# A change to a kernel

A Trainium2 kernel in raw Bass. Each change is traced through the code before it is run; then its result is given, and at the end why.

## The inputs

From the reference program:

~~~python
D_MODEL = 1024
BATCH = 1
SEQ = 256
DEPTH = 2
DEC_BATCH = 8
DEC_SEQ = 1
PAST_LEN = 2048
PAGE_SIZE = 128
N_RET_LAYERS = (DEPTH + 1) // 2
N_HG_LAYERS = DEPTH // 2
RET_HEADS = 4
RET_DK = D_MODEL // RET_HEADS
RET_DV = 2 * D_MODEL // RET_HEADS
RET_QK = RET_HEADS * RET_DK
RET_V = RET_HEADS * RET_DV
HG_EXPAND = 128
HG_HEADS = D_MODEL // HG_EXPAND
HG_DK = HG_EXPAND
HG_DV = D_MODEL // HG_HEADS
HG_W = HG_HEADS * HG_DK
D_FF = 2816
N_EXPERTS = 8
TOP_K = 2
D_FF_EXPERT = 3584
CHUNK = 64
ROPE_THETA = 10000.0
NORM_EPS = 1e-6
GN_EPS = 1e-5
kernel_name = "retnet_hgrn2_hybrid_moe_step"
F32 = jnp.float32
_drawn_inputs = setup_inputs
def setup_inputs(seed: int = 0) -> dict:
    key = jax.random.key(seed)
    ks = jax.random.split(key, 24)
    nrm = lambda k, shape, s: jax.random.normal(k, shape, F32) * s
    d = D_MODEL
    return {
        "x_prompt": nrm(ks[0], (BATCH, SEQ, d), 1.0),
        "x_sample": nrm(ks[1], (DEC_BATCH, DEC_SEQ, d), 1.0),
        "state_retention": nrm(ks[2], (N_RET_LAYERS, DEC_BATCH, RET_HEADS, RET_DK, RET_DV), 0.1),
        "state_hgrn": nrm(ks[3], (N_HG_LAYERS, DEC_BATCH, HG_HEADS, HG_DK, HG_DV), 0.5),
        "norm_mix_g": 1.0 + nrm(ks[4], (DEPTH, d), 0.02),
        "norm_ffn_g": 1.0 + nrm(ks[5], (DEPTH, d), 0.02),
        "final_norm_g": 1.0 + nrm(ks[6], (d,), 0.02),
        "ret_w_in": nrm(ks[7], (N_RET_LAYERS, d, 2 * RET_QK + 2 * RET_V), d ** -0.5),
        "ret_gn_g": 1.0 + nrm(ks[8], (N_RET_LAYERS, RET_V), 0.02),
        "ret_w_out": nrm(ks[9], (N_RET_LAYERS, RET_V, d), RET_V ** -0.5),
        "hg_w_in": nrm(ks[10], (N_HG_LAYERS, d, 4 * HG_W), d ** -0.5),
        "hg_lb_param": 1.0 + nrm(ks[11], (DEPTH, HG_W), 0.1),
        "hg_norm_g": 1.0 + nrm(ks[12], (N_HG_LAYERS, HG_HEADS * HG_DV), 0.02),
        "hg_w_out": nrm(ks[13], (N_HG_LAYERS, HG_HEADS * HG_DV, d), (HG_HEADS * HG_DV) ** -0.5),
        "ffn_w_gate": nrm(ks[14], (N_RET_LAYERS, d, D_FF), d ** -0.5),
        "ffn_w_up": nrm(ks[15], (N_RET_LAYERS, d, D_FF), d ** -0.5),
        "ffn_w_down": nrm(ks[16], (N_RET_LAYERS, D_FF, d), D_FF ** -0.5),
        "moe_router": nrm(ks[17], (N_HG_LAYERS, d, N_EXPERTS), d ** -0.5),
        "moe_w_gate": nrm(ks[18], (N_HG_LAYERS, N_EXPERTS, d, D_FF_EXPERT), d ** -0.5),
        "moe_w_up": nrm(ks[19], (N_HG_LAYERS, N_EXPERTS, d, D_FF_EXPERT), d ** -0.5),
        "moe_w_down": nrm(ks[20], (N_HG_LAYERS, N_EXPERTS, D_FF_EXPERT, d), D_FF_EXPERT ** -0.5),
    }
def setup_inputs(seed=0):
    import zlib
    import numpy as np
    out = dict(_drawn_inputs(seed))
    spreads = {}
    factors = {}
    for name, (base, spread) in spreads.items():
        noise = np.random.default_rng([zlib.crc32(name.encode()), seed]).standard_normal(out[name].shape)
        drawn = base * np.exp(spread * noise) if base else spread * noise
        out[name] = __import__('jax').numpy.asarray(drawn.astype(out[name].dtype))
    for name, factor in factors.items():
        out[name] = (out[name] * factor).astype(out[name].dtype)
    return out
~~~

## The kernel

This version passes the check below. Parts that the changes do not touch are left out, as marked.

~~~python
from contextlib import ExitStack
import numpy as np
import concourse.bass as bass
from concourse import mybir
ALU = mybir.AluOpType
ACT = mybir.ActivationFunctionType
F32 = mybir.dt.float32
F32R = mybir.dt.float32r
I32 = mybir.dt.int32
U32 = mybir.dt.uint32
AX = mybir.AxisListType
P = 128
D = 1024
KD = D // P
NP_ = 256
NS = 8
NT = NP_ + NS
PAST = 2048
RH, RDK, RDV = 4, 256, 512
# ... lines 20 to 22 left out
NE, FE = 8, 3584
C = 96
ROUNDS = -(-NT // C)
# ... lines 26 to 28 left out
PIECE = 4096
RING = 7
DRING = 3
N_SLOT = 3
HI_SLOT = 4
MOE_SLOT = (0, 3, 5, 6, 1, 2, 4, RING)
MRING = len(MOE_SLOT)
FPL = 4
UNITS = 6
# ... lines 38 to 41 left out
EXPERT = tuple((kind, h, z) for h in range(2) for kind in ("g", "u") for z in range(4)) + \
    tuple(("d", h, z) for h in range(2) for z in range(4))
EP = len(EXPERT)
GROUP_PIECES = 4
# ... lines 46 to 52 stand in the diff
NCONST = _at
FIRST = CONST["cos"][0]
def constants():
    c = np.zeros((P, NCONST), np.float32)
    def put(name, v):
        a, b = CONST[name]
        c[:v.shape[0], a:b] = v.reshape(v.shape[0], -1)
    f = np.float32
    half = RDK // 2
    inv = np.power(f(10000.0), -np.arange(half, dtype=f) / f(half)).astype(f)
    pos = np.concatenate([np.arange(NP_), PAST + np.zeros(NS)]).astype(f)
# ... lines 64 to 75 left out
    for st in range(2):
        for h in range(RH):
            do[:, st, h] = np.exp((NP_ - 1 - st * P - np.arange(P)) * lg[h]) * scale
    put("dout", do.astype(f))
    sel = np.zeros((P, NS), f)
# ... lines 81 to 83 left out
    put("osel", sel)
    put("ident", np.eye(P, dtype=f))
    put("mean_d", np.full((P, P), 1.0 / D, f))
    put("mean_gn", np.full((P, P), 1.0 / RDV, f))
    put("ones", np.ones((P, P), f))
# ... lines 89 to 100 stand in the diff
    va = np.ones((P, 3), f)
    va[NS:, 2] = 0
    put("valid", va)
    put("reset", np.broadcast_to((np.arange(NP_) % CHUNK != 0), (P, NP_)).astype(f))
    lv = np.zeros((P, 7, P), f)
# ... lines 106 to 108 left out
    put("lvl", lv)
    put("place", 1 + np.arange(P) % 32)
    put("eps", np.broadcast_to(np.array([NEPS, GEPS]), (P, 2)).astype(f))
    return c
GAMMA = [float(np.float32(1.0 - 2.0 ** (-5 - h))) for h in range(RH)]
GAIN = (0, 16, 8)
GAIN3 = 24
VEC = {"mix": 0, "ffn": 16, "gn": 32, "hgn": 48, "lb": 56}
NVEC = 72
QK_TILES = [[2 * h, 2 * h + 1, 8 + 2 * h, 9 + 2 * h] for h in range(RH)]
# ... lines 119 to 124 stand in the diff
    return [h for h in range(RH) if TURN_TILE[h] == t]
HG_STEP = (0, 1, 2, 3, 5, 6, 8, 9, 10, 11)
HG_LEVEL = (None, 8, 7, 0, 1, 2, 3, 4, 5, 6)
HG_TILE = [("hi", i) for i in range(8)] + [("hg", i) for i in range(8)]
# ... lines 129 to 131 left out
def fills():
    order = []
    add = order.append
# ... lines 135 to 149 left out
    def retention_fills(t):
# ... lines 151 to 166 left out
        for p in pairs_after(t):
            if p % 4 == 0:
                add((("orow", p // 4), 3))
            for u in (2 * p, 2 * p + 1):
# ... lines 171 to 183 stand in the diff
    for i in range(FT):
        tile("fg", i)
        tile("fu", i)
    for i in range(8):
# ... lines 188 to 234 left out
def hybrid_step(nc, ins, outs):
    FILL, BANKS = fills()
    with ExitStack() as ctx:
        def sb(name, shape, dt=F32, scope=ctx):
            return scope.enter_context(nc.sbuf_tensor(name, shape, dt))
        def sem(name):
            return ctx.enter_context(nc.semaphore(name))
        cst = sb("cst", [P, NCONST])
        vec = sb("vec", [P, NVEC])
        lbt = sb("lbt", [P, 8, 8])
        small = sb("small", [P, 320])
        with ExitStack() as mixers:
            ring = sb("ring", [P, RING * PIECE], scope=mixers)
            x_mem = sb("xT", [P, KD * NT], scope=mixers)
            arena = sb("arena", [P, 14256], scope=mixers)
            h_mem = sb("hT", [P, KD * NT], scope=mixers)
            std = sb("std", [P, NT], scope=mixers)
            rstd = sb("rstd", [P, NT], scope=mixers)
# ... lines 253 to 276 left out
        ps = ctx.enter_context(nc.psum_tensor("ps", [P, 8, 512], F32))
        def piece(s):
            return ring[:, s * PIECE:(s + 1) * PIECE]
        def cc(name):
            a, b = CONST[name]
            return cst[:, a:b]
        ident, ones = cc("ident"), cc("ones")
        cos, sin = cc("cos"), cc("sin")
        dmask = cc("dmask").rearrange("p (h t) -> p h t", h=RH)
# ... lines 286 to 292 stand in the diff
            n = int(np.prod(shape))
            v = tensor[:, a:a + n]
            if len(shape) == 2:
                return v.rearrange("p (a b) -> p a b", a=shape[0])
            if len(shape) == 3:
                return v.rearrange("p (a b c) -> p a b c", a=shape[0], b=shape[1])
            return v
        xT = part(x_mem, 0, KD, NT)
        hT = part(h_mem, 0, KD, NT)
        scratch = (HI_SLOT + 1) * PIECE
        n_hi = part(n_hi_mem, 0, KD, NT)
        n_lo = part(n_lo_mem, 0, KD, NT)
        o_hi = part(o_hi_mem, 0, 16, NT)
        o_lo = part(o_lo_mem, 0, 16, NT)
        oH_hi = part(o_hi_mem, 0, KD, NT)
        oH_lo = n_hi
        x_in = part(arena, 0, 3, D)
        vrow = part(arena, 3 * D, P)
        qT = part(arena, 0, 8, NT)
        kT = part(arena, 2112, 8, NT)
        v_tok = part(arena, 4224, 2, 2048)
# ... lines 314 to 322 stand in the diff
        o_rows = part(ring, scratch + UNITS * 1024 + 1024, RDV)
        spare = N_SLOT * PIECE + KD * NT
        q_pad = part(ring, spare, 2, 16, 32)
        prob = part(ring, spare + 1024, 384)
        kdec = part(ring, spare + 1408, 2, 256)
# ... lines 328 to 330 left out
        h_hi = part(h_parts, 0, KD, NT)
        h_lo = part(h_parts, KD * NT, KD, NT)
# ... lines 333 to 353 left out
        zeros = part(ring, scratch + 7168, 1, D)
        osq = part(arena, 0, 8, NT)
        table_mark = part(small, 318, 2)
        std8 = arena[:, 13568:13568 + NT]
        rstd8 = arena[:, 13568 + NT:13568 + 2 * NT]
# ... lines 359 to 427 left out
        s_c2 = sem("further_constants_loaded")
# ... lines 429 to 454 left out
        hid_hi_ok = sem("hidden_high")
        hid_ok = sem("hidden_low")
        fw_hi_ok = sem("dense_weights_high")
# ... lines 458 to 464 stand in the diff
        sq_bias_ok = sem("half_mean_square_ready")
        std_tok_ok = sem("token_std_ready")
        e_in = sem("softmax_shifted")
        fin_in = sem("combined")
        s_store = sem("ret_state_stored")
        unit_s = [sem(f"unit_state_in{j}") for j in range(UNITS)]
        unit_pe = sem("pair_multiplied")
        unit_decayed = sem("unit_decayed")
        unit_out = [sem(f"unit_stored{j}") for j in range(UNITS)]
        sq_ok = sem("o_squares")
        r8_ok = sem("row_rstd_ready")
        o_ok = sem("o_ready")
# ... lines 477 to 502 left out
        zero_ok = sem("zeros_ready")
        zero_stored = sem("zeros_stored")
# ... lines 505 to 517 left out
        def bank(name, parts=P):
            return ps[0:parts, FILL[name][0], :]
        def filled(eng, name):
            b, k = FILL[name]
            eng.wait_ge(bank_full[b], k + 1)
        def frees(ins, name):
            ins.then_inc(bank_free[FILL[name][0]], 1)
        def freed(eng, name):
            b, k = FILL[name]
            eng.wait_ge(bank_free[b], k + 1)
        rwi = ins["ret_w_in"][0].rearrange("(k p) n -> p k n", p=P)
        rwo = ins["ret_w_out"][0].rearrange("(k p) n -> p k n", p=P)
# ... lines 530 to 558 left out
        LAST_READ = {0: ("hg", 7), 1: ("hw", 3), 2: ("hw", 7), N_SLOT: ("hg", 7), HI_SLOT: ("hw", 7)}
        where, need, got = {}, {}, [0] * DRING
        for n, (name, loads) in enumerate(dense):
# ... lines 562 to 564 left out
        blocks = []
        for h in range(RH):
            for j, i in enumerate(QK_TILES[h]):
                blocks.append((("qk", i), ("rwq", h), 2048 * (j // 2), 256, 8, P * (j % 2), 0, 8, 0))
            for n in range(4):
# ... lines 570 to 578 stand in the diff
            blocks.append((("fu", i), ("fgu", i // 2), 2048, 256, 8, P * (i % 2), 0, 8, 0))
        for a in range(4):
            for kh in range(2):
                for q in range(2):
                    for k0, k1 in ((0, 6), (6, 11)):
                        blocks.append((("fd", 2 * a + q), ("fd", 2 * a + kh), 0, 256, 11, P * q, k0, k1, 11 * kh))
        F1 = len(blocks)
        for a, kind in enumerate(("hf", "hq", "hi", "hg")):
            for i in range(8):
                blocks.append(((kind, i), ("hwi", 2 * a + i // 4), 0, 512, 8, P * (i % 4), 0, 8, 0))
        for i in range(8):
            blocks.append((("hw", i), ("hwo", i // 4), 0, 512, 8, P * (i % 4), 0, 8, 0))
# ... lines 591 to 595 left out
        def consumed(eng, n):
            if block_closes(n):
                filled(eng, blocks[n][0])
            else:
                eng.wait_ge(fw_used, sum(not block_closes(m) for m in range(n + 1)))
        def blocks_of(name):
            return [n for n in range(NB) if blocks[n][0] == name]
        def block_view(memory, n):
            _, _, off, w, nk, col, k0, k1, _ = blocks[n]
# ... lines 605 to 613 left out
        def block_closes(n):
            return blocks[n][7] + blocks[n][8] == DEPTH.get(blocks[n][0][0], KD)
# ... lines 616 to 647 left out
        def _(sp):
            sp.wait_ge(s_x, 32)
            for n, (name, loads) in enumerate(dense):
# ... lines 651 to 658 left out
                if n == 2:
                    sp.dma_start(cst[:, a:b], ins["consts"][:, a:b]).then_inc(s_c2, 16)
# ... lines 661 to 708 left out
            last = sp.value_load(last_visit[0:1, 0:1], min_val=NE - 1, max_val=ROUNDS * NE - 1)
            sp.wait_ge(w_used, last * EP + (2 * MRING + 3))
            sp.dma_start(marks[0:1, 0:16], ins["consts"][0:1, 0:16]).then_inc(w_seen, 16)
            sp.wait_ge(y_store, last * 32 + 64)
# ... lines 713 to 720 left out
        def _(pool):
            nc.gpsimd.memset(ring[:, spare:spare + 1024], 0.0).then_inc(pad_zero, 1)
            def load_state(u):
                b, h = unit_of(u)
                j = u % UNITS
                if u >= UNITS:
                    pool.wait_ge(unit_out[j], 16 * (u // UNITS))
# ... lines 728 to 732 left out
            for p_ in range(PAIRS):
                for u in (2 * p_, 2 * p_ + 1):
                    b, h = unit_of(u)
                    freed(pool, ("vb", u))
                    pool.dma_start(ret_out[b, h], unit[:, u % UNITS, :].rearrange("p (k e) -> p k e", k=2))\
                        .then_inc(unit_out[u % UNITS], 16)
                for u in (2 * p_ + 4, 2 * p_ + 5):
                    if UNITS <= u < NS * RH:
                        load_state(u)
            for h in range(UNITS):
# ... lines 743 to 748 stand in the diff
            nz = YROWS // P
            pool.dma_start(y_scr[:, :].rearrange("(t p) d -> p t d", p=P),
                           zeros.to_broadcast([P, nz, D])).then_inc(zero_stored, 16)
# ... lines 752 to 787 left out
        def _(act):
            A = nc.scalar
            steps = [0]
            def link(i):
                steps[0] += 1
                i.then_inc(act_step, 1)
                act.wait_ge(act_step, steps[0])
# ... lines 795 to 803 left out
            def gain_high(n, hi, k):
                A.activation(hi[:, k, :], xT[:, k, :], ACT.Copy, scale=vec[:, GAIN[n] + k:GAIN[n] + k + 1])\
                    .then_inc(h_hi_ok, 1)
            def square(n, c):
                A.activation(sq_at[n][:, 2 * c:2 * c + 2, :], xT[:, 2 * c:2 * c + 2, :], ACT.Square).then_inc(squares, 1)
            def root(n):
                filled(act, ("ms", n))
                frees(A.activation(std[:, :], bank(("ms", n))[:, 0:NT], ACT.Sqrt, bias=eps_n), ("ms", n))
            def high_part(n):
                if blocks[n][1] == ("rwq", 0) and blocks[n][2] == 0:
                    act.wait_ge(first_arrived, 16)
                else:
                    act.wait_ge(arrived[where[blocks[n][1]]], need[blocks[n][1]])
                if n >= FPL:
                    consumed(act, n - FPL)
                A.copy(block_hi(n), block_raw(n)).then_inc(fw_hi_ok, 1)
            def ahead(name):
# ... lines 821 to 826 stand in the diff
                frees(A.copy(xT[:, 4 * (j % 2):4 * (j % 2) + 4, P:2 * P],
                             bank(("xt", j)).rearrange("p (a t) -> p a t", a=4)), ("xt", j))
                for i in (0, 4, 5, 2) if j == 2 else (1, 3):
                    freed(act, ("xt", i))
                if j == 3:
                    high_part(0)
                for k in range(4 * (j % 2), 4 * (j % 2) + 4):
                    gain_high(0, n_hi, k)
            for c in range(4):
                square(0, c)
            for n in range(1, FPL):
# ... lines 838 to 843 stand in the diff
                    i = 4 * h + j - 4
                    ahead(("v", i))
                else:
                    ahead(("g", j))
                    freed(act, ("g", j))
                    A.activation(gT[:, j, :], gT[:, j, :], ACT.Silu).then_inc(g_silu, 1)
# ... lines 850 to 852 left out
                if h and j == 1:
                    act.wait_ge(s_c2, 16)
# ... lines 855 to 866 left out
                if h and j == 4:
                    act.wait_ge(s_store, 16 * g) if g else None
# ... lines 869 to 872 left out
                    act.dma_start(ret_pout[g], s_out.rearrange("p (k e) -> p k e", k=2)).then_inc(s_store, 16)
                for p_ in pairs_after(t):
                    hd = p_ // 4
                    if p_ % 4 == 3:
                        filled(act, ("orow", hd))
                        if hd:
                            filled(act, ("sot", hd - 1))
                        frees(A.copy(o_rows, bank(("orow", hd))), ("orow", hd))
                    else:
                        act.wait_ge(unit_pe, 3 * hd + p_ % 4 + 1)
# ... lines 883 to 910 stand in the diff
                if n == F0:
                    root(1)
                if kind == "fg":
                    freed(act, ("fg", i))
                    A.activation(sg[:, i % 2, :], sg[:, i % 2, :], ACT.Silu).then_inc(gs_ok, 1)
                if kind == "fu":
                    act.wait_ge(hid_full, i + 1)
                    A.copy(hid_hi[:, i, :], hid[:, i % 2, :]).then_inc(hid_hi_ok, 1)
                if kind == "fd" and block_closes(n) and i == 2:
# ... lines 920 to 966 left out
            for t in range(16):
# ... lines 968 to 1000 left out
                if t == 12:
# ... lines 1002 to 1007 left out
                    for j in range(2):
                        freed(act, ("ho", 2 * j))
                        freed(act, ("ho", 2 * j + 1))
                        A.activation(osq[:, 4 * j:4 * j + 4, :], oH[:, 4 * j:4 * j + 4, :], ACT.Square).then_inc(sq_ok, 1)
# ... lines 1012 to 1022 left out
            for h in range(HH):
                freed(act, ("hrs", h))
                A.copy(oH_hi[:, h, :], oH[:, h, :]).then_inc(o_hi_ok, 1)
# ... lines 1026 to 1056 left out
            with act.Fori(0, rounds) as r:
                for e in range(NE):
# ... lines 1059 to 1062 left out
                    for q in range(2):
                        A.copy(y_out[64 * q:64 * q + 32], ps[64 * q + 32:64 * q + 64, b:b + TG, :]).then_inc(y_half_ok, 1)
# ... lines 1065 to 1068 left out
                    for h in range(2):
# ... lines 1070 to 1072 left out
                        A.activation(act_g, ps[:, b:b + TG, 0:GW], ACT.Silu).then_inc(gate_ok, 1)
            A.activation(red3[:, 0:1], eps_n, ACT.Sqrt)
            act.wait_ge(w_used, rounds * (NE * EP) + 1)
            for t in range(TG):
                A.copy(y_hi[:, t, :], ps[:, moe_bank(NE - 1, 4) + t, :]).then_inc(last_hi_ok, 1)
            for t in range(3):
                m = P if t < 2 else NS
                act.wait_ge(fin_in, t + 1)
                A.activation(squares_at[t][0:m], yf[0:m, t, :], ACT.Square, accum_out=fsum[0:m, t:t + 1]).then_inc(fin_sq, 1)
# ... lines 1082 to 1085 left out
            act.wait_ge(s_store, 16 * RH)
# ... lines 1087 to 1089 left out
            for s_ in range(UNITS):
                act.wait_ge(unit_out[s_], 16 * len(range(s_, NS * RH, UNITS)))
        @block.vector
        def _(dve):
            V = nc.vector
            steps = [0]
            def link(i):
                steps[0] += 1
                i.then_inc(dve_step, 1)
                dve.wait_ge(dve_step, steps[0])
# ... lines 1100 to 1113 left out
            def bounds():
                link(V.tensor_tensor(lbt[:, 0, :], a0, a1, ALU.max))
                link(V.tensor_tensor(lbt[:, 1, :], a0, lbt[:, 0, :], ALU.subtract))
                V.tensor_tensor(lbt[:, 2, :], a1, lbt[:, 0, :], ALU.subtract).then_inc(lb_in, 1)
# ... lines 1118 to 1126 left out
            def gain_low(n, hi, lo, k):
                dve.wait_ge(h_hi_ok, 8 * n + k + 1)
                V.scalar_tensor_tensor(out=lo[:, k, :], in0=xT[:, k, :], scalar=vec[:, GAIN[n] + k:GAIN[n] + k + 1],
                                       in1=hi[:, k, :].bitcast(F32), op0=ALU.mult, op1=ALU.subtract).then_inc(h_ready, 1)
# ... lines 1131 to 1136 left out
            def low_part(n):
                dve.wait_ge(fw_hi_ok, n + 1)
                V.tensor_tensor(block_lo(n), block_raw(n), block_hi(n).bitcast(F32), ALU.subtract).then_inc(fw_lo_ok, 1)
            def ahead(name):
                for n in blocks_of(name):
                    if n + FPL < NB:
                        low_part(n + FPL)
# ... lines 1144 to 1182 left out
            def pad_q(h):
# ... lines 1184 to 1186 left out
                if h >= 2:
                    filled(dve, ("orow", h - 2))
                for k in range(2):
                    i = V.tensor_scalar(q_pad[:, h % 2, 8 * k:8 * k + 8, 0].rearrange("p (c r) -> p c r", c=2),
# ... lines 1191 to 1199 stand in the diff
                g = h - 1
                if t == 1:
                    ahead(("qk", QK_TILES[0][0]))
                    row_scale(0)
                    dve.wait_ge(s_rot, 16)
                    for tab in (cos, sin):
                        i = V.tensor_tensor(tab, tab, rstd[:, :], ALU.mult)
                    link(i)
# ... lines 1208 to 1221 left out
                if h < RH and j >= 4:
# ... lines 1223 to 1226 left out
                    V.tensor_tensor(tmpT[:, i % 2, 0:NP_], bank(("v", i))[:, 0:NP_], rstd[:, 0:NP_], ALU.mult)
                    frees(V.tensor_tensor(v_smp[:, i, :], bank(("v", i))[:, NP_:NT], rstd[:, NP_:NT], ALU.mult), ("v", i))
                    ahead(("v", i))
                    if j > 4:
                        v_rows(4 * h + j - 5)
                if h == RH:
                    if j == 5:
# ... lines 1234 to 1241 stand in the diff
                    frees(V.tensor_tensor(oT[:, 4 * h:4 * h + 4, NP_:NT], v_smp[:, 4 * h:4 * h + 4, :],
                                          bank(("kq", h))[:, 0:NS].unsqueeze(1).to_broadcast([P, 4, NS]), ALU.mult),
                          ("kq", h))
                if h and j == 0:
                    v_rows(4 * h - 1)
                    dve.wait_ge(s_c2, 16)
# ... lines 1248 to 1251 left out
                    V.tensor_tensor(prob[:, 0:256], s[:, 0:256], dmask[:, g, :], ALU.mult)
                    frees(V.tensor_tensor(prob[:, 256:384], s[:, 256:384], dmask[:, g, 0:P], ALU.mult), ("sc", g))
                for p_ in pairs_after(t - 1):
                    update(2 * p_)
                    update(2 * p_ + 1)
                for hd in turns_after(t):
                    filled(dve, ("sot", hd))
                    freed(dve, ("kq", hd))
# ... lines 1260 to 1296 stand in the diff
            for n in range(F0, F1):
                kind, i = blocks[n][0]
                if n == F0:
                    low_part(n + FPL)
# ... lines 1301 to 1417 left out
            def gate(h):
                return V.scalar_tensor_tensor(out=oH[:, h, :], in0=oH[:, h, :],
                                              scalar=vec[:, VEC["hgn"] + h:VEC["hgn"] + h + 1],
                                              in1=hgt[:, h, :], op0=ALU.mult, op1=ALU.mult)
            def head_scaled(h):
                filled(dve, ("hrs", h))
                frees(V.tensor_tensor(oH[:, h, :], oH[:, h, :], bank(("hrs", h))[:, 0:NT], ALU.mult), ("hrs", h))
# ... lines 1425 to 1435 left out
            for t in range(16):
# ... lines 1437 to 1460 left out
                if t == 13:
                    dve.wait_ge(sq_ok, RH + 2)
# ... lines 1463 to 1469 left out
                if t == 13:
                    freed(dve, ("hvar", 0))
                    V.reciprocal(rstd8, std8).then_inc(r8_ok, 1)
            for h in range(HH):
                dve.wait_ge(o_hi_ok, RH + h + 1)
                V.tensor_tensor(oH_lo[:, h, :], oH[:, h, :], oH_hi[:, h, :].bitcast(F32), ALU.subtract).then_inc(o_ok, 1)
# ... lines 1476 to 1479 left out
            V.tensor_tensor(w_pad[:, :, 0:8], w_rt,
                            vec[:, GAIN3:GAIN3 + 8].unsqueeze(2).to_broadcast([P, 8, 8]), ALU.mult).then_inc(rt_ok, 1)
# ... lines 1482 to 1523 left out
            V.tensor_tensor(top2, m8[:, :, 0:2], m8[:, :, 0:1].to_broadcast([P, 3, 2]), ALU.subtract).then_inc(e_in, 1)
# ... lines 1525 to 1576 left out
            V.tensor_copy(pos_wide, pos_slot.unsqueeze(2).to_broadcast([P, 3, P])).then_inc(last_pos_ok, 1)
            dve.wait_ge(route_ok, 1)
            rounds = dve.value_load(nri[0:1, 0:1], min_val=1, max_val=ROUNDS)
            with dve.Fori(0, rounds) as r:
                for e in range(NE):
                    i = r * NE + e
                    b = moe_bank(e - 1, 4)
                    for q in range(2):
                        z = slice(64 * q, 64 * q + 32)
                        dve.wait_ge(y_half_ok, i * 2 + (q + 1))
                        V.tensor_tensor(y_out[z], ps[z, b:b + TG, :], y_out[z], ALU.add).then_inc(y_ok, 1)
                    for h in range(2):
# ... lines 1589 to 1591 left out
                        V.tensor_tensor(act_g, act_g, ps[:, b:b + TG, 0:GW], ALU.mult).then_inc(mult_ok, 1)
# ... lines 1593 to 1597 left out
                    if e == 0:
                        dve.wait_ge(last_pos_full, r + 1)
                        for t in range(TG):
                            V.tensor_scalar(last_sel[:, t, :], ps[:, POS_BANK, 0:NT], 32.0 * t, cc("place"),
                                            ALU.subtract, ALU.is_equal).then_inc(last_sel_ok, 1)
# ... lines 1603 to 1632 left out
        def _(pe):
            def claim(name):
                b, k = FILL[name]
                if k:
                    pe.wait_ge(bank_free[b], k)
            def close(ins, name):
                ins.then_inc(bank_full[FILL[name][0]], 1)
            def keep_busy(last, *columns):
                freed(pe, last)
                for n in columns:
                    mm(bank(last)[:, 0:n], ident, cst[:, 0:n])
            def mm(out, lhsT, rhs, first=True, last=True):
                return nc.tensor.matmul(out, lhsT, rhs, start=first, stop=last)
# ... lines 1646 to 1658 left out
            close(i, ("xt", 4))
            pe.wait_ge(s_v, 80)
            close(nc.tensor.transpose(bank(("xt", 5))[:, 0:NVEC], vrow[0:NVEC, :], ident[0:NVEC, 0:NVEC]), ("xt", 5))
            turn_x(1)
            turn_x(3)
            def mean_square(n):
                claim(("ms", n))
                for k in range(KD):
                    if k % 2 == 0:
# ... lines 1668 to 1674 stand in the diff
                    claim(name)
                pe.wait_ge(fw_hi_ok, n + 1)
                for k in range(k0, k1):
                    kk = base + k
                    if ready:
# ... lines 1680 to 1685 stand in the diff
                if block_closes(n):
                    close(i, name)
                else:
                    i.then_inc(fw_used, 1)
            def normed(n_norm):
                return lambda k: pe.wait_ge(h_ready, 8 * n_norm + k + 1)
            def project(name, n_norm=None):
                for n in blocks_of(name):
                    product(n, n_hi, n_lo, None if n_norm is None else normed(n_norm))
# ... lines 1695 to 1739 left out
            def sample_kq(h):
                pe.wait_ge(k_smp_ok, h + 1)
                pe.wait_ge(s_c2, 16)
# ... lines 1743 to 1746 left out
            def sample_pair(p_):
# ... lines 1748 to 1751 left out
                for c in range(2):
                    u = 2 * p_ + c
                    pe.wait_ge(unit_s[u % UNITS], 16 * (u // UNITS + 1))
# ... lines 1755 to 1764 left out
                for c in range(2):
                    u = 2 * p_ + c
                    claim(("vb", u))
                    for e in range(4):
                        col = v_smp[:, 4 * h + e, 2 * r + c:2 * r + c + 1].to_broadcast([P, P])
                        i = nc.tensor.transpose(bank(("vb", u))[:, P * e:P * e + P], col, ident)
                    close(i, ("vb", u))
            def sample_turn(h):
                freed(pe, ("orow", h))
                claim(("sot", h))
                for e in range(4):
# ... lines 1776 to 1781 stand in the diff
                    project(("qk", QK_TILES[h][j]), 0 if t == 0 else None)
                    if t == 0:
                        mean_square(0)
# ... lines 1785 to 1799 left out
                    to_tokens(tmpT[:, i % 2, :], ("v", i), ("vtr", i), False)
                if h < RH and j == 7:
                    sample_kq(h)
                for p_ in pairs_after(t):
# ... lines 1804 to 1843 stand in the diff
            for a, kind in enumerate(("hf", "hq")):
                for i in range(8):
                    project((kind, i), 2 if a + i == 0 else None)
                    if a + i == 0:
                        mean_square(2)
            def rows_of_i(t):
# ... lines 1850 to 1852 left out
                claim(("itr", h))
# ... lines 1854 to 1941 left out
            def head_squares():
                claim(("hvar", 0))
                for h in range(HH):
                    pe.wait_ge(sq_ok, RH + 1 + h // 4)
# ... lines 1946 to 1948 left out
            for t in range(16):
# ... lines 1950 to 1957 left out
                    attention_product(p)
                if t == 12:
                    head_outputs()
# ... lines 1961 to 1970 stand in the diff
                    pe.wait_ge(rt_ok, 1)
                    claim(("lg", 0))
                i = mm(bank(("lg", 0), 32)[:, 0:NT], w_pad[:, k, :], xT[:, k, :], k == 0, k == 7)
                if k == 7:
                    close(i, ("lg", 0))
                for t in range(3):
                    m = P if t < 2 else NS
                    name = ("tok", t, k // 4)
                    if k % 4 == 0:
                        claim(name)
# ... lines 1981 to 1983 left out
            for i in range(8):
                for n in blocks_of(("hw", i)):
                    product(n, oH_hi, oH_lo, (lambda k: pe.wait_ge(o_ok, RH + k + 1)) if i == 0 else None)
# ... lines 1987 to 2026 left out
            last = pe.value_load(last_visit[0:1, 0:1], min_val=NE - 1, max_val=ROUNDS * NE - 1)
# ... lines 2028 to 2073 left out
            pe.wait_ge(mult_ok, last * 2 + 3)
# ... lines 2075 to 2092 left out
def kernel(**inputs):
# ... lines 2094 to 2098 left out
    ins = {n: nc.dram_tensor("in_" + n, a.shape, mybir.dt.from_np(a.dtype), kind="ExternalInput").ap()
# ... lines 2100 to 2104 left out
~~~

## The check

Each version is built for the chip and then run in the instruction-level simulator with its race detector on. The run must end, and the outputs must be finite and agree with the reference within bounds. A version can fail by a data race, a semaphore race, a deadlock, NaN or inf, wrong values, a read of memory that it has not written, or a refusal by the build. The simulator fills memory that was never written with NaN and refuses most reads of bytes that still belong to an earlier tile.

## Change 1, to the kernel above

~~~diff
--- before.py
+++ after.py
@@ -46,7 +46,7 @@
 CONST = {}
 _at = 0
 for _n, _w in (("ident", P), ("mean_d", P), ("eps", 2),
-               ("cos", NT), ("sin", NT), ("dmask", RH * 256), ("dout", 2 * RH), ("osel", NS), ("mean_gn", P), ("ones", P), ("col_gn", 64), ("col_hg", 64), ("hsel", NS), ("rowsel", 8 * P),
+               ("cos", NT), ("sin", NT), ("dmask", RH * 256), ("dout", 2 * RH), ("osel", NS), ("mean_gn", P), ("ones", P), ("col_gn", 64), ("col_hg", 64), ("hsel", NS), ("work", 4 * NT),
                ("ltri", P), ("slot", C), ("exp8", 8), ("valid", 3), ("reset", NP_), ("lvl", 7 * P), ("place", 1)):
     CONST[_n] = (_at, _at + _w)
     _at += _w
@@ -89,12 +89,9 @@
     put("col_gn", np.broadcast_to(np.eye(2, 32) / RDV, (P, 2, 32)).astype(f))
     put("col_hg", np.broadcast_to(np.eye(2, 32) / P, (P, 2, 32)).astype(f))
     hs = np.zeros((P, NS), f)
-    rs = np.zeros((P, 8, P), f)
     for j in range(8):
         hs[32 * (j % 4) + j // 4, j] = 1
-        rs[32 * (j % 4) + j // 4, j] = 1
     put("hsel", hs)
-    put("rowsel", rs)
     put("ltri", (s < t).astype(f))
     put("slot", np.broadcast_to(np.arange(1, C + 1), (P, C)).astype(f))
     put("exp8", np.broadcast_to(np.arange(8), (P, 8)).astype(f))
@@ -119,6 +116,13 @@
 PAIRS = NS * RH // 2
 PAIR_TILE = [8 + 12 * p // 5 for p in range(PAIRS)]
 TURN_TILE = [PAIR_TILE[4 * h + 3] + 2 for h in range(RH)]
+NORM_TILE = {}
+for _h, _tiles in enumerate(((18, 19, 21, 22), (27, 29, 30, 33), (37, 38, 39, 40))):
+    for _kind, _t in zip(("mup", "mu", "vap", "var"), _tiles):
+        NORM_TILE[(_kind, _h)] = _t
+NORM_BANK = {("mup", 0): 4, ("mu", 2): 4, ("var", 2): 4, ("mup", 3): 4, ("vap", 3): 4, ("mu", 3): 6, ("var", 3): 6}
+def norms_after(t, *kinds):
+    return [(kind, h) for kind, h in NORM_TILE if NORM_TILE[(kind, h)] == t and kind in kinds]
 def pairs_after(t):
     return [p for p in range(PAIRS) if PAIR_TILE[p] == t]
 def turns_after(t):
@@ -171,13 +175,12 @@
                 add((("vb", u), 6 + u % 2))
         for g in turns_after(t):
             add((("sot", g), 5))
+        for name in norms_after(t, "mup", "mu", "vap", "var"):
+            add((name, NORM_BANK.get(name, 5)))
     for t in range(8 * RH + 16):
         retention_fills(t)
-    for h in range(RH):
-        add((("mu", h), (4, 5, 7, 6)[h]))
-    add((("var", 0), 4))
-    for h in range(RH):
-        add((("rs", h), (5, 6, 7, 4)[h]))
+    for kind in ("mup", "mu", "vap", "var"):
+        add(((kind, RH - 1), NORM_BANK[(kind, RH - 1)]))
     for i in range(8):
         tile("wo", i)
     add((("ms", 1), 7))
@@ -286,7 +289,7 @@
         dout = cc("dout").rearrange("p (s h) -> p s h", s=2)
         col_gn = cc("col_gn").rearrange("p (h m) -> p h m", h=2)
         col_hg = cc("col_hg").rearrange("p (h m) -> p h m", h=2)
-        rowsel = cc("rowsel").rearrange("p (h m) -> p h m", h=8)
+        hsel = cc("hsel")
         lvl = cc("lvl").bitcast(I32).rearrange("p (l m) -> p l m", l=7)
         eps_n, eps_g = cc("eps")[:, 0:1], cc("eps")[:, 1:2]
         def part(tensor, a, *shape):
@@ -314,9 +317,8 @@
         gT = part(arena, 4224, 16, NT)
         oT = part(arena, 8448, 16, NT)
         rot = part(arena, 12672, 4, NT)
-        sqg = [part(arena, 12672, 4, NT), part(arena, 13728, 2, NT), part(ring, scratch + UNITS * 1024, 2, NT)]
-        def square_of(h, e):
-            return sqg[1 + e // 2][:, e % 2, :] if h % 2 else sqg[0][:, e, :]
+        o_sq = cc("work").rearrange("p (e t) -> p e t", e=4)
+        group_std = part(ring, (HI_SLOT + 1) * PIECE + 7680, NT)
         tmpT = part(arena, 13728, 2, NT)
         unit = part(ring, scratch, UNITS, 1024)
         s_out = part(ring, scratch + UNITS * 1024, 1024)
@@ -458,7 +460,8 @@
         fw_lo_ok = sem("dense_weights_low")
         fw_used = sem("dense_weights_used")
         o_hi_ok = sem("o_high")
-        sq_summed = sem("squares_summed")
+        scaled_ok = sem("group_scaled")
+        gated_ok = sem("group_gated")
         rt_ok = sem("router_times_gain")
         h_tok_ok = sem("normed_rows_ready")
         sq_tok_ok = sem("token_squares")
@@ -570,9 +573,11 @@
                 blocks.append((("v", 4 * h + n), ("rwv", h), 0, 512, 8, P * n, 0, 8, 0))
         for i in range(16):
             blocks.append((("g", i), ("rwg", i // 4), 0, 512, 8, P * (i % 4), 0, 8, 0))
-        for i in range(8):
-            for k in (0, 8):
-                blocks.append((("wo", i), ("rwo", i // 2), 0, 256, 16, P * (i % 2), k, k + 8, 0))
+        W0 = len(blocks)
+        for i, k0, k1 in [(i, k0, k0 + 6) for i in range(4) for k0 in (0, 6)] + \
+                [(0, 12, 16), (1, 12, 16), (2, 12, 16), (4, 0, 8), (3, 12, 16), (4, 8, 16)] + \
+                [(i, k0, k0 + 8) for i in range(5, 8) for k0 in (0, 8)]:
+            blocks.append((("wo", i), ("rwo", i // 2), 0, 256, 16, P * (i % 2), k0, k1, 0))
         F0 = len(blocks)
         for i in range(FT):
             blocks.append((("fg", i), ("fgu", i // 2), 0, 256, 8, P * (i % 2), 0, 8, 0))
@@ -743,6 +748,7 @@
                 pool.wait_ge(unit_out[h], 16 * len(range(h, NS * RH, UNITS)))
             pool.wait_ge(s_store, 16 * RH)
             filled(pool, ("sot", RH - 1))
+            pool.wait_ge(scaled_ok, RH)
             nc.gpsimd.memset(hq_pad, 0.0).then_inc(hq_zero, 1)
             nc.gpsimd.memset(zeros, 0.0).then_inc(zero_ok, 1)
             pool.wait_ge(zero_ok, 1)
@@ -821,6 +827,19 @@
                 for n in blocks_of(name):
                     if n + FPL < NB:
                         high_part(n + FPL)
+            def norm_part(kind, h):
+                filled(act, (kind, h))
+                frees(A.copy(std[:, :], bank((kind, h))[:, 0:NT]), (kind, h))
+            def norm_square(h):
+                freed(act, ("mu", h))
+                A.activation(o_sq, oT[:, 4 * h:4 * h + 4, :], ACT.Square).then_inc(sq_ok, 1)
+            def norm_root(h):
+                filled(act, ("var", h))
+                if h:
+                    act.wait_ge(scaled_ok, h)
+                frees(A.activation(group_std, bank(("var", h))[:, 0:NT], ACT.Sqrt, bias=eps_g), ("var", h))
+            def head_high(h):
+                A.copy(o_hi[:, 4 * h:4 * h + 4, :], oT[:, 4 * h:4 * h + 4, :]).then_inc(o_hi_ok, 1)
             act.wait_ge(s_c, 16)
             for j in (2, 3):
                 filled(act, ("xt", j))
@@ -838,6 +857,8 @@
                 high_part(n)
             for t in range(8 * RH + 16):
                 h, j = min(t // 8, RH), t % 8 if t < 8 * RH else t - 8 * RH
+                for _, hd in norms_after(t - 1, "mu"):
+                    norm_square(hd)
                 if h < RH and j < 4:
                     ahead(("qk", QK_TILES[h][j]))
                 elif h < RH:
@@ -883,28 +904,33 @@
                     for u in (2 * p_, 2 * p_ + 1):
                         S = unit[:, u % UNITS, :]
                         A.activation(S, S, ACT.Copy, scale=GAMMA[hd]).then_inc(unit_decayed, 1)
-            for h in range(RH):
-                freed(act, ("mu", h))
-                if h == 1:
-                    act.wait_ge(s_store, 16 * RH)
-                if h > 1:
-                    act.wait_ge(sq_summed, h - 1)
-                if h % 2:
-                    A.activation(sqg[1], oT[:, 4 * h:4 * h + 2, :], ACT.Square)
-                    A.activation(sqg[2], oT[:, 4 * h + 2:4 * h + 4, :], ACT.Square).then_inc(sq_ok, 1)
-                else:
-                    A.activation(sqg[0], oT[:, 4 * h:4 * h + 4, :], ACT.Square).then_inc(sq_ok, 1)
-            filled(act, ("var", 0))
-            frees(A.activation(std[:, :], bank(("var", 0))[:, 0:NT], ACT.Sqrt, bias=eps_g), ("var", 0))
-            for h in range(RH):
-                freed(act, ("rs", h))
-                A.copy(o_hi[:, 4 * h:4 * h + 4, :], oT[:, 4 * h:4 * h + 4, :]).then_inc(o_hi_ok, 1)
-            for i in range(8):
-                ahead(("wo", i))
-                freed(act, ("wo", i))
-                gain_high(1, h_hi, i)
-                if i % 2:
-                    square(1, i // 2)
+                for kind, hd in norms_after(t, "mup", "vap", "var"):
+                    if kind == "var":
+                        norm_root(hd)
+                    else:
+                        norm_part(kind, hd)
+                if h == RH and j in (5, 9, 13):
+                    act.wait_ge(gated_ok, j // 4)
+                    head_high(j // 4 - 1)
+            last = RH - 1
+            norm_part("mup", last)
+            for n in range(W0, F0):
+                if n == W0 + 2:
+                    norm_part("vap", last)
+                    norm_root(last)
+                if n == W0 + 4:
+                    act.wait_ge(scaled_ok, RH)
+                    head_high(last)
+                high_part(n + FPL)
+                if n == W0:
+                    norm_square(last)
+                    A.activation(table_mark[:, 0:1], eps_n, ACT.Sqrt)
+                if block_closes(n):
+                    i = blocks[n][0][1]
+                    freed(act, ("wo", i))
+                    gain_high(1, h_hi, i)
+                    if i % 2:
+                        square(1, i // 2)
             for n in range(F0, F1):
                 kind, i = blocks[n][0]
                 high_part(n + FPL)
@@ -1191,9 +1217,31 @@
                                         qT[:, 2 * h + k, NP_:NT].rearrange("p (r c) -> p c r", c=2), GAMMA[h], None,
                                         ALU.mult)
                 i.then_inc(q_pad_ok, 1)
-            def gate_gain(j):
+            def o_head(h):
+                return oT[:, 4 * h:4 * h + 4, :]
+            def gate(j):
                 dve.wait_ge(g_silu, j + 1)
-                V.tensor_scalar(gT[:, j, :], gT[:, j, :], vec[:, VEC["gn"] + j:VEC["gn"] + j + 1], None, ALU.mult)
+                gain = vec[:, VEC["gn"] + j:VEC["gn"] + j + 1]
+                if j < 4 * RH - 4:
+                    i = V.scalar_tensor_tensor(out=oT[:, j, :], in0=oT[:, j, :], scalar=gain, in1=gT[:, j, :],
+                                               op0=ALU.mult, op1=ALU.mult)
+                else:
+                    i = V.tensor_scalar(gT[:, j, :], gT[:, j, :], gain, None, ALU.mult)
+                if j % 4 == 3:
+                    i.then_inc(gated_ok, 1)
+            def centred(h):
+                filled(dve, ("mu", h))
+                frees(V.tensor_tensor(o_head(h), o_head(h), bank(("mu", h))[:, 0:NT].unsqueeze(1).to_broadcast([P, 4, NT]),
+                                      ALU.subtract), ("mu", h))
+            def normalized(h):
+                freed(dve, ("var", h))
+                link(V.reciprocal(group_std, group_std))
+                V.tensor_tensor(o_head(h), o_head(h), group_std.unsqueeze(1).to_broadcast([P, 4, NT]), ALU.mult)\
+                    .then_inc(scaled_ok, 1)
+            def head_low(h):
+                dve.wait_ge(o_hi_ok, h + 1)
+                V.tensor_tensor(o_lo[:, 4 * h:4 * h + 4, :], o_head(h), o_hi[:, 4 * h:4 * h + 4, :].bitcast(F32),
+                                ALU.subtract).then_inc(o_ok, 1)
             rotated = [0]
             for t in range(8 * RH + 16):
                 h, j = min(t // 8, RH), t % 8 if t < 8 * RH else t - 8 * RH
@@ -1234,8 +1282,14 @@
                         filled(dve, ("st", 3, 1))
                     scaled(gT[:, j, :], ("g", j))
                     ahead(("g", j))
-                    if j:
-                        gate_gain(j - 1)
+                for _, hd in norms_after(t - 1, "var"):
+                    normalized(hd)
+                if h == RH and j:
+                    if j % 4 == 1 and j < 4 * RH - 4:
+                        dve.wait_ge(scaled_ok, j // 4 + 1)
+                    gate(j - 1)
+                if h == RH and j in (6, 10, 14):
+                    head_low(j // 4 - 1)
                 if h < RH and j == 7:
                     freed(dve, ("v", 4 * h + 3))
                     filled(dve, ("kq", h))
@@ -1260,37 +1314,33 @@
                     o = oT[:, 4 * hd:4 * hd + 4, NP_:NT]
                     frees(V.tensor_tensor(o, o, bank(("sot", hd))[:, 0:32].rearrange("p (a b) -> p a b", a=4), ALU.add),
                           ("sot", hd))
-            gate_gain(15)
-            def o_head(h):
-                return oT[:, 4 * h:4 * h + 4, :]
-            for h in range(RH):
-                filled(dve, ("mu", h))
-                frees(V.tensor_tensor(o_head(h), o_head(h),
-                                      bank(("mu", h))[:, 0:NT].unsqueeze(1).to_broadcast([P, 4, NT]),
-                                      ALU.subtract), ("mu", h))
-            for h in range(RH):
-                dve.wait_ge(sq_ok, h + 1)
-                V.tensor_tensor(o_head(h), o_head(h), gT[:, 4 * h:4 * h + 4, :], ALU.mult)
-            freed(dve, ("var", 0))
-            V.reciprocal(rstd[:, :], std[:, :]).then_inc(r8_ok, 1)
-            for h in range(RH + 1):
-                if h < RH:
-                    filled(dve, ("rs", h))
-                    frees(V.tensor_tensor(o_head(h), o_head(h),
-                                          bank(("rs", h))[:, 0:NT].unsqueeze(1).to_broadcast([P, 4, NT]),
-                                          ALU.mult), ("rs", h))
-                if h:
-                    dve.wait_ge(o_hi_ok, h)
-                    V.tensor_tensor(o_lo[:, 4 * h - 4:4 * h, :], o_head(h - 1), o_hi[:, 4 * h - 4:4 * h, :].bitcast(F32),
-                                    ALU.subtract).then_inc(o_ok, 1)
-            for i in range(9):
-                if i < 8:
+                for _, hd in norms_after(t, "mu"):
+                    centred(hd)
+            gate(4 * RH - 1)
+            last = RH - 1
+            centred(last)
+            pending = []
+            for n in range(W0, F0):
+                i = blocks[n][0][1]
+                if n == W0 + 1:
+                    dve.wait_ge(gated_ok, RH)
+                    dve.wait_ge(sq_ok, RH)
+                    link(V.tensor_tensor(o_head(last), o_head(last), gT[:, 4 * last:4 * last + 4, :], ALU.mult))
+                if n == W0 + 2:
+                    normalized(last)
+                if n == W0 + 4:
+                    head_low(last)
+                if block_closes(n):
                     filled(dve, ("wo", i))
                     frees(V.tensor_tensor(xT[:, i, :], xT[:, i, :], bank(("wo", i))[:, 0:NT], ALU.add), ("wo", i))
-                    ahead(("wo", i))
-                if i:
-                    freed(dve, ("wo", i - 1))
-                    gain_low(1, h_hi, h_lo, i - 1)
+                low_part(n + FPL)
+                if block_closes(n):
+                    for m in pending:
+                        freed(dve, ("wo", m))
+                        gain_low(1, h_hi, h_lo, m)
+                    pending = [i]
+            freed(dve, ("wo", 7))
+            gain_low(1, h_hi, h_lo, 7)
             for h in range(UNITS):
                 dve.wait_ge(unit_out[h], 16 * len(range(h, NS * RH, UNITS)))
             dve.wait_ge(s_store, 16 * RH)
@@ -1668,7 +1718,7 @@
                         pe.wait_ge(squares, 4 * n + k // 2 + 1)
                     i = mm(bank(("ms", n))[:, 0:NT], cc("mean_d"), sq_at[n][:, k, :], k == 0, k == KD - 1)
                 close(i, ("ms", n))
-            def product(n, x_hi, x_lo, ready=None):
+            def product(n, x_hi, x_lo, ready=None, between=None):
                 name, _, _, _, _, _, k0, k1, base = blocks[n]
                 o = bank(name)[:, 0:NT]
                 if k0 + base == 0:
@@ -1680,6 +1730,8 @@
                         ready(kk)
                     mm(o, block_hi(n)[:, k - k0, :], x_hi[:, kk, :], kk == 0, False)
                     mm(o, block_hi(n)[:, k - k0, :], x_lo(kk) if x_lo is hid_lo else x_lo[:, kk, :], False, False)
+                if between:
+                    between()
                 pe.wait_ge(fw_lo_ok, n + 1)
                 for k in range(k0, k1):
                     i = mm(o, block_lo(n)[:, k - k0, :], x_hi[:, base + k, :], False, block_closes(n) and k == k1 - 1)
@@ -1776,6 +1828,25 @@
                     o = bank(("sot", h))[:, NS * e:NS * e + NS]
                     i = mm(o, o_rows[:, P * e:P * e + P], cc("osel"))
                 close(i, ("sot", h))
+            def norm_product(kind, h):
+                name = (kind, h)
+                if kind == "mup":
+                    pe.wait_ge(s_c2, 16)
+                    freed(pe, ("sot", h))
+                    freed(pe, ("o", h, 0))
+                    freed(pe, ("o", h, 1))
+                if kind == "vap":
+                    pe.wait_ge(sq_ok, h + 1)
+                if kind in ("mup", "vap"):
+                    claim(name)
+                    for e in range(4):
+                        x = oT[:, 4 * h + e, :] if kind == "mup" else o_sq[:, e, :]
+                        i = mm(ps[32 * e:32 * e + 32, FILL[name][0], 0:NT], col_gn[:, 0, :], x)
+                else:
+                    freed(pe, ("mup" if kind == "mu" else "vap", h))
+                    claim(name)
+                    i = mm(bank(name)[:, 0:NT], ones, std[:, :])
+                close(i, name)
             for t in range(8 * RH + 16):
                 h, j = min(t // 8, RH), t % 8 if t < 8 * RH else t - 8 * RH
                 if h < RH and j < 4:
@@ -1804,40 +1875,23 @@
                     sample_pair(p_)
                 for hd in turns_after(t):
                     sample_turn(hd)
-            for h in range(RH):
-                freed(pe, ("sot", h))
-            pe.wait_ge(s_c2, 16)
-            for h in range(RH):
-                freed(pe, ("o", h, 0))
-                freed(pe, ("o", h, 1))
-                claim(("mu", h))
-                for e in range(4):
-                    i = mm(bank(("mu", h))[:, 0:NT], cc("mean_gn"), oT[:, 4 * h + e, :], e == 0, e == 3)
-                close(i, ("mu", h))
-            claim(("var", 0))
-            for h in range(RH):
-                pe.wait_ge(sq_ok, h + 1)
-                for e in range(4):
-                    i = mm(ps[32 * h:32 * h + 32, FILL[("var", 0)][0], 0:NT], col_gn[:, 0, :], square_of(h, e), e == 0, e == 3)
-                if h < 2:
-                    i.then_inc(sq_summed, 1)
-            close(i, ("var", 0))
-            keep_busy(("orow", 3), 512, 512)
-            pe.wait_ge(r8_ok, 1)
-            for h in range(RH):
-                claim(("rs", h))
-                close(mm(bank(("rs", h))[:, 0:NT], rowsel[:, h, :], rstd[:, :]), ("rs", h))
-            keep_busy(("orow", 3), 384)
-            for i in range(8):
-                for n in blocks_of(("wo", i)):
-                    product(n, o_hi, o_lo, (lambda k: pe.wait_ge(o_ok, k // 4 + 1)) if i == 0 else None)
+                for kind, hd in norms_after(t, "mup", "mu", "vap", "var"):
+                    norm_product(kind, hd)
+            norm_product("mup", RH - 1)
+            for n in range(W0, F0):
+                ready = (lambda k: pe.wait_ge(o_ok, k // 4 + 1)) if n in (W0, W0 + 1, W0 + 8) else None
+                between = (lambda: norm_product("mu", RH - 1)) if n == W0 else \
+                    (lambda: norm_product("vap", RH - 1)) if n == W0 + 2 else None
+                product(n, o_hi, o_lo, ready, between)
+                if n == W0 + 2:
+                    norm_product("var", RH - 1)
             for n in range(F0, F1):
                 kind, i = blocks[n][0]
                 if kind == "fd":
                     product(n, hid_hi, hid_lo, (lambda k: pe.wait_ge(hid_ok, k + 1)) if i == 0 else None)
                 else:
                     if n == F0:
-                        keep_busy(("rs", 1), 512, 384)
+                        keep_busy(("var", RH - 1), 512, 384)
                     product(n, h_hi, h_lo, normed(1) if n == F0 else None)
                     if n == F0:
                         mean_square(1)
@@ -1961,10 +2015,10 @@
                 if t == 13:
                     state_product()
                     head_squares()
-            pe.wait_ge(r8_ok, 2)
+            pe.wait_ge(r8_ok, 1)
             for h in range(HH):
                 claim(("hrs", h))
-                close(mm(bank(("hrs", h))[:, 0:NT], rowsel[:, h, :], rstd8), ("hrs", h))
+                close(mm(bank(("hrs", h))[:, 0:NT], hsel[:, h:h + 1].to_broadcast([P, P]), rstd8), ("hrs", h))
             def finished(k):
                 freed(pe, ("hw", k))
                 if not k:
~~~

### Trace

**Step 1. Hunks in order.**
- CONST: "rowsel" (1024) becomes "work" (4*264 = 1056); the `put` of rowsel goes.
- NORM_TILE, NORM_BANK and `norms_after` are new; the fills gain mup, mu, vap and var per head.
- `hsel` view, `o_sq` in "work", `group_std` in ring; `sqg` goes.
- Semaphores `scaled_ok`, `gated_ok` replace `sq_summed`.
- "wo" blocks: 16 become 20, with W0.
- Pool waits `scaled_ok` before its memsets.
- ACT, DVE and PE spread group norm over tiles 18 to 40; the last head is interleaved with "wo".
- `keep_busy` moves to var 3; `r8_ok` 2 becomes 1; "hrs" uses broadcast hsel.

**Step 2. Constants.** Is "work" loaded over or read unwritten? It is zero in `constants()` and lies after "cos". ACT waits `s_c2` at t=9 and first writes `o_sq` at t=20, after that load. Growth is 32 floats, 128 bytes per partition; the allocations at lines 253 to 276 are left out, so a total cannot be formed. `keep_busy` reads columns 0 to 511 only, below "work".

**Step 3. Schedule.** PAIR_TILE is 8,10,12,15,17,20,22,24,27,29,32,34,36,39,41,44; TURN_TILE is 17,26,36,46. Head 0: mup 18, mu 19, vap 21, var 22. Head 1: 27,29,30,33. Head 2: 37,38,39,40. Each mup follows its turn. Fills add pairs, sot, norms in that order within t; PE issues `sample_pair`, `sample_turn`, `norm_product` in that order. Each new fill has one `close` and one `frees` (mup, vap, var by ACT; mu by DVE), so bank counts stay exact.

**Step 4. Arithmetic.** `col_gn[:, 0, :]` has 1/512 in column 0 and zeros elsewhere. The four matmuls, e=0..3, write quadrants 0, 32, 64, 96 of one bank, each with start. The Trainium skill's PSUM page makes the zero region bank times quadrant, so none clears another. All 128 rows are written, 124 of them zero. ACT copies them to `std`, and `ones` sums them over partitions: the mean on every row. Squares of the centred values give the variance likewise.

**Step 5. `std` reuse.** Writers include the mup copy, the vap copy and later `root(1)`. Can the vap copy overwrite data that mu still reads? ACT passed `freed(act, ("mu", h))` in `norm_square` first. Can the next mup copy hit var's read? `norm_root` waited `filled(act, ("var", h))`. The first copy follows `row_scale(0)` at DVE t=1, through sot 0, which DVE frees at t=17. `rstd` is no longer overwritten, as `scaled(gT...)` needs.

**Step 6. `o_sq` and `group_std`.** The next `norm_square` follows the vap copy of the previous head, which waited for its fill. `group_std` is scratch+7680..7944; `o_rows` ends at 7680, and the ring end is scratch+8192. `zeros` (7168..8192) overlaps it, but `pool.wait_ge(scaled_ok, RH)` precedes the memset. Rewriting by ACT waits `scaled_ok >= h`; DVE's reciprocal is linked before the multiply. Lines 328 to 330 and 333 to 353 are left out, so other users there are unseen.

**Step 7. Main loop, middle trip.** Head 2: DVE centres at the end of t=38, ACT squares at the start of 39, PE does vap at the end of 39, ACT copies, PE var at 40, ACT root waits `scaled_ok` 2 (DVE t=34). DVE at t=41 (j=9) runs `normalized(2)` before `dve.wait_ge(scaled_ok, 3)` and `gate(8)`. j=1 wants 1, present since t=23; j=5 wants 2, present since t=34. `gate(3)`, `gate(7)`, `gate(11)` at j=4, 8, 12 raise `gated_ok` to 1, 2, 3, which ACT awaits at j=5, 9, 13. `head_low` at j=6, 10, 14 awaits `o_hi_ok` 1, 2, 3. No waiter precedes its producer in a cycle.

**Step 8. Earlier writes of `o_hi` and `o_lo`.** These now start at t=37, whereas before they came after the loop. Their memories are defined in left-out lines. The question is whether they cover live n_hi, qT, kT or gT; no printed line shows such an overlap.

**Step 9. "wo" blocks.** W0..W0+7 are tiles 0 to 3 with k 0..6 and 6..12; W0+8, +9, +10 close 0, 1, 2; W0+11 opens 4; W0+12 closes 3; W0+13 closes 4. Each has at most 8*128 columns. Ready waits: W0 wants `o_ok` 1,2, W0+1 wants 2,3, W0+8 wants 4. `consumed` counts non-closing blocks by predicate, so order changes are harmless. Four tiles are open together: if `tile` rotated over fewer than four banks this would hang, but that function is left out.

**Step 10. Tail by hand.** ACT copies mup 3; PE does W0 high parts, then mu 3. DVE centres, ACT does `high_part(W0+4)` and squares head 3. DVE at W0 does `low_part(W0+4)`, at W0+1 waits `gated_ok` 4 and `sq_ok` 4, multiplies and links. PE at W0+2 waits `sq_ok` 4 and does vap in bank 4, freed by the mup copy; ACT copies it; PE does var in bank 6, freed by `centred`. ACT roots, DVE normalizes: `scaled_ok` 4. ACT at W0+4 runs `head_high(3)`; DVE `head_low(3)` gives `o_ok` 4, in time for W0+8. PE meanwhile runs W0+3 to W0+7, whose weight parts come from ACT and DVE steps four blocks back. The W0 to W0+3 parts came from `ahead(("g", 12..15))`. Closed.

**Step 11. Closing tiles.** DVE adds wo i, frees it, then does `low_part(n + FPL)`; ACT's `high_part(n + FPL)` needs only the fill. Close order is 0..7, matching `h_hi_ok` 8+m+1. W0+11 claims wo 4; a bank from wo 0 was freed at W0+8. The last `gain_low` is 7. Weight rwo 0 is needed until W0+9, rwo 1 until W0+12; the reload waits at lines 651 to 658 are left out.

**Step 12. Removed waits and operands.** `sq_summed` has no printed user left. ACT's `s_store` wait guarded the old `sqg[2]` over `s_out`, now gone. `r8_ok` has one increment left, matching 1. `hsel[:, h:h+1].to_broadcast([P, P])` equals the old rowsel slice; `sample_pair` already passes a broadcast column to a transpose, whose data operand the Trainium skill's TensorE page gives as `in.T @ identity`. `gate` is redefined only after its last call.

**Step 13. Weighing.** No fault follows from the printed lines. The riskiest new access is `group_std` against `zeros`, closed by `pool.wait_ge(scaled_ok, RH)`. Residual doubt sits in the unseen aliases of `o_hi` and `o_lo`, and in the bank rotation for four open tiles. The forecast is that the version passes.

Verdict before the run: it passes the check (chance of passing: 75 in 100).

### Result

The version passed the check. It also gave the right result on a Trainium2 chip.

## Why change 1 passed

A near version failed with a data race:

~~~text
RaceCondition: Single-core race (core 0)
WRITE(ring) without proper synchronization with prior op READ(ring) that updates zeros_stored to 16, but this WRITE only waited on zeros_stored >= 0. The prior op is SDMA packets on SWDGE queue 0 (qPoolDynamic) engines 0,1,2,3,4,5,6,7,8,9,10,11,12,13,14,15 (#64 on engine 0).
Prior Instruction I-796 :  PL DMACopy wait:S[zeros_ready]>=1 out=[dt.float32@y_scr_set:[[1024, 128], [131072, 20], [1, 1024]]] in=[dt.float32@ring_set+27648:[[28672, 128], [0, 20], [1, 1024]]] queue=qPoolDynamic mode=Copy oob_is_err=True cce_op=AluOpType.bypass single_packet=False ant_dge_precooked=False  update:S[zeros_stored]+=16
[cut]
~~~

From that version to this one:

~~~diff
--- before.py
+++ after.py
@@ -749,4 +749,5 @@
             pool.wait_ge(s_store, 16 * RH)
             filled(pool, ("sot", RH - 1))
+            pool.wait_ge(scaled_ok, RH)
             nc.gpsimd.memset(hq_pad, 0.0).then_inc(hq_zero, 1)
             nc.gpsimd.memset(zeros, 0.0).then_inc(zero_ok, 1)
~~~

The place most easily broken is `group_std`, which takes 264 words of the ring from (HI_SLOT+1)*PIECE+7680 = 28160 to 28424. `zeros` starts at scratch+7168 = 27648 and ends at 28672, so it covers all of `group_std`.

Pool's other printed waits before the memset of `zeros` end at `filled(pool, ("sot", RH - 1))`, which PE closes at t=46. The last head's `norm_root(last)` and `V.reciprocal(group_std, group_std)` come later, in the "wo" tail. The added `pool.wait_ge(scaled_ok, RH)` is met by head 3's multiply, the last reader of `group_std`. The linked reciprocal and the ACT root precede that multiply, so the memset of `zeros` and its DMA follow every access.

The near version lacks only this wait. Its message names the DMA that reads `ring_set+27648` into `y_scr_set`, and a ring write that waited on `zeros_stored >= 0` only. The writing instruction is cut off; it is likely the last head's Sqrt or reciprocal on `group_std`. The deciding rule comes from the message: a write over bytes that a DMA reads must be ordered with that read, after it or before it. The wait instead puts the read after the write. No printed line on the way to the fourth `scaled_ok` waits for Pool's later work, so no cycle forms.

The trace in hindsight. The forecast was right. Step 6 decided it: it found that `zeros` (7168..8192) covers `group_std` (7680..7944) and named the Pool wait, and step 13 ranked that access first. The near version's race confirms it.

Step 11 is false in "ACT's `high_part(n + FPL)` needs only the fill": it first waits `arrived[...]` for the block's weights, and `consumed` means the fill only when block n closes its tile. The tail order is unaffected.

Steps 8, 9 and 11 left doubts on left-out lines: the aliases of `o_hi` and `o_lo`, the banks for four open "wo" tiles, the reload waits. The pass settles these for the simulated run, and the chip gave the right result.

To carry over. When a scratch buffer moves into memory that another engine later clears and reads by DMA, add up both ranges, and check that the clear waits for the scratch's last reader rather than for an earlier step of the same phase.
